# A change to a kernel

A Trainium2 kernel in raw Bass. Each change is traced through the code before it is run; then its result is given, and at the end why.

## The inputs

From the reference program:

~~~python
D_MODEL = 1024
BATCH = 1
SEQ = 1024
DEPTH = 1
DEC_BATCH = 1
DEC_SEQ = 1024
PAST_LEN = 128
MIX_WIDTH = D_MODEL
ATTN_WIDTH = MIX_WIDTH // 2
POOL_WIDTH = MIX_WIDTH - ATTN_WIDTH
HEAD_DIM = 64
N_HEADS = ATTN_WIDTH // HEAD_DIM
N_KV_HEADS = 2
GQA_GROUP = N_HEADS // N_KV_HEADS
KV_WIDTH = N_KV_HEADS * HEAD_DIM
ROT_PAIRS = HEAD_DIM // 4
ROPE_THETA = 10000.0
GRID_W = 64
Q_BLOCK = 128
POOL_WINDOWS = (2, 4, 8, 16)
N_POOL_GROUPS = len(POOL_WINDOWS)
POOL_GROUP_W = POOL_WIDTH // N_POOL_GROUPS
IN_WIDTH = ATTN_WIDTH + 2 * KV_WIDTH + POOL_WIDTH
N_EXPERTS = 16
CAPACITY_FACTOR = 2
D_FF = 2048
LN_EPS = 1e-5
RMS_EPS = 1e-6
ALPHA = (2.0 * DEPTH) ** 0.25
BETA = (8.0 * DEPTH) ** -0.25
kernel_name = "hybrid_attn_pool_ec_moe_encoder"
_drawn_inputs = setup_inputs
def setup_inputs(seed: int = 0) -> dict:
    key = jax.random.key(seed)
    ks = jax.random.split(key, 20)
    f32 = jnp.float32
    nrm = lambda k, shape, s: jax.random.normal(k, shape, f32) * s
    return {
        "x_prompt": jax.random.normal(ks[0], (BATCH, SEQ, D_MODEL), f32),
        "x_sample": jax.random.normal(ks[1], (DEC_BATCH, DEC_SEQ, D_MODEL), f32),
        "ln_in_g": 1.0 + nrm(ks[2], (D_MODEL,), 0.02),
        "ln_in_b": nrm(ks[3], (D_MODEL,), 0.02),
        "w_in": nrm(ks[4], (DEPTH, D_MODEL, IN_WIDTH), D_MODEL ** -0.5),
        "q_norm_g": 1.0 + nrm(ks[5], (DEPTH, HEAD_DIM), 0.02),
        "k_norm_g": 1.0 + nrm(ks[6], (DEPTH, HEAD_DIM), 0.02),
        "w_pool": nrm(ks[7], (DEPTH, N_POOL_GROUPS, POOL_GROUP_W, POOL_GROUP_W), POOL_GROUP_W ** -0.5),
        "pool_scale": 1.0 + nrm(ks[8], (DEPTH, POOL_WIDTH), 0.02),
        "w_out": nrm(ks[9], (DEPTH, MIX_WIDTH, D_MODEL), BETA * MIX_WIDTH ** -0.5),
        "ln1_g": 1.0 + nrm(ks[10], (DEPTH, D_MODEL), 0.02),
        "ln1_b": nrm(ks[11], (DEPTH, D_MODEL), 0.02),
        "w_router": nrm(ks[12], (DEPTH, D_MODEL, N_EXPERTS), D_MODEL ** -0.5),
        "w_gate": nrm(ks[13], (DEPTH, N_EXPERTS, D_MODEL, D_FF), D_MODEL ** -0.5),
        "w_up": nrm(ks[14], (DEPTH, N_EXPERTS, D_MODEL, D_FF), D_MODEL ** -0.5),
        "w_down": nrm(ks[15], (DEPTH, N_EXPERTS, D_FF, D_MODEL), BETA * D_FF ** -0.5),
        "ln2_g": 1.0 + nrm(ks[16], (DEPTH, D_MODEL), 0.02),
        "ln2_b": nrm(ks[17], (DEPTH, D_MODEL), 0.02),
    }
def setup_inputs(seed=0):
    import zlib
    import numpy as np
    out = dict(_drawn_inputs(seed))
    spreads = {}
    factors = {'ln_in_b': 2.867,
     'q_norm_g': 8.0,
     'k_norm_g': 8.0,
     'pool_scale': 7.677,
     'ln1_g': 2.688,
     'ln1_b': 2.755,
     'ln2_g': 2.855,
     'ln2_b': 2.874}
    for name, (base, spread) in spreads.items():
        noise = np.random.default_rng([zlib.crc32(name.encode()), seed]).standard_normal(out[name].shape)
        drawn = base * np.exp(spread * noise) if base else spread * noise
        out[name] = __import__('jax').numpy.asarray(drawn.astype(out[name].dtype))
    for name, factor in factors.items():
        out[name] = (out[name] * factor).astype(out[name].dtype)
    return out
~~~

## The kernel

This version passes the check below. Parts that the changes do not touch are left out, as marked.

~~~python
import numpy as np
from contextlib import ExitStack
import concourse.bass as bass
from concourse import mybir
def encoder_layer(nc, x, ln_in_g, ln_in_b, w_in, qk_gain, w_pool, pool_scale, w_out, ln1_g, ln1_b, w_router,
                  w_gate, w_up, w_down, ln2_g, ln2_b, rope_cos, rope_sin, pool_edge, eye, flip, out):
    f32, f32r, u32 = mybir.dt.float32, mybir.dt.float32r, mybir.dt.uint32
    ALU, ACT, AX = mybir.AluOpType, mybir.ActivationFunctionType, mybir.AxisListType
    P = 128
    TOK, D = x.shape
    GROUPS = 2
    SEQ = TOK // GROUPS
    KD = D // P
    HD = 64
    HEADS, KVH = 8, 2
# ... lines 16 to 23 left out
    CAP = 2 * SEQ // E
    LN_EPS, RMS_EPS, ALPHA = 1e-5, 1e-6, 2.0 ** 0.25
    TILES = TOK // P
    GT = SEQ // P
# ... lines 28 to 38 left out
    with ctx:
        def sem(name):
            return ctx.enter_context(nc.semaphore(name))
        def alloc(stack):
            return lambda name, shape, dt=f32: stack.enter_context(nc.sbuf_tensor(name, shape, dt))
        def palloc(stack):
            return lambda name, shape, dt=f32: stack.enter_context(nc.psum_tensor(name, shape, dt))
        def at(eng, value):
            return value if isinstance(value, int) else eng.snap(value)
        def steps(eng, n, body):
            body(0, True, False)
            with eng.Fori(1, n - 1) as i:
                body(i, False, False)
            body(n - 1, False, True)
        sb = alloc(ctx)
# ... lines 54 to 64 left out
        early = sb("early", [P, max(GT * (QC + 2 * HD), W_RING * D)])
        q_raw = early[:, 0:GT * QC].rearrange("p (t c) -> p t c", c=QC)
        k_raw = early[:, GT * QC:GT * (QC + HD)].rearrange("p (t c) -> p t c", c=HD)
        v_raw = early[:, GT * (QC + HD):GT * (QC + 2 * HD)].rearrange("p (t c) -> p t c", c=HD)
# ... lines 69 to 71 left out
        sb, pb = alloc(sa), palloc(sa)
# ... lines 73 to 84 left out
        sin_t = sb("sin_t", [P, TILES, HD])
        qkg = sb("qkg", [P, QKW])
        sq = sb("sq", [P, QKW])
        qn = sb("qn", [P, 2, QKW])
        rot = sb("rot", [P, QKW])
        xln = sb("xln", [P, 2, D])
        qkv = sb("qkv", [P, 2, KVH, KVC])
        ust = sb("ust", [P, 2, NW, 2 * P])
        ss = sb("ss", [P, 2, 16])
        rn = sb("rn", [P, 2, 16])
        ps_xt = [pb(f"ps_xt{i}", [P, KD, P]) for i in range(2)]
        ps_q = pb("ps_q", [P, AW])
        ps_kv = pb("ps_kv", [P, 512])
        ps_u = [pb(f"ps_u{i}", [P, 2, 2 * P]) for i in range(2)]
        sa.close()
        keep = ExitStack()
        sb = alloc(keep)
        SLOTS = KVH * GROUPS
        QH = HEADS // KVH
        PAIR_H = QH // 2
        mix_at = sb("mix_at", [P, KVH, PAIR_H, TOK])
        mix_pl = sb("mix_pl", [P, NW, TOK])
        sB = ExitStack()
        sb, pb = alloc(sB), palloc(sB)
        QB = 2 * P
        NQB = QH * SEQ // QB
        kd_h = sb("kd_h", [P, GT, P], f32r)
        kd_l = sb("kd_l", [P, GT, P], f32r)
        kt_h = sb("kt_h", [P, 2 * SEQ], f32r)
        kt_l = sb("kt_l", [P, 2 * SEQ], f32r)
# ... lines 115 to 120 stand in the diff
        o_hl = sb("o_hl", [P, 2, QB])
        at_tok = sb("at_tok", [P, GT, 2 * HD])
        nmax = sb("nmax", [P, 2])
        rsum = sb("rsum", [P, 2 * GT])
        rinv = sb("rinv", [P, 2 * GT])
        ident2 = sb("ident2", [P, HD])
        upad = sb("upad", [P, SEQ + 2 * PAD])
        win_a = sb("win_a", [P, SEQ + 2 * PAD])
        win_b = sb("win_b", [P, SEQ + 2 * PAD])
        edge_t = sb("edge_t", [P, NW, 2, PAD])
        wp_sb = sb("wp_sb", [P, NW, P])
        psc = sb("psc", [P, NW])
        ps_s = [pb(f"ps_s{i}", [P, SEQ]) for i in range(2)]
        ps_t = [pb(f"ps_t{i}", [P, 4, P]) for i in range(2)]
        ps_pv = pb("ps_pv", [P, 512])
        ps_m = pb("ps_m", [P, 4, P])
        sB.close()
        sc = ExitStack()
        sb, pb = alloc(sc), palloc(sc)
        KM = w_out.shape[0] // P
        wo_h = sb("wo_h", [P, KM, D], f32r)
        wo_l = sb("wo_l", [P, KM, D], f32r)
        wr_sb = sb("wr_sb", [P, KD, E])
        mx_h = sb("mx_h", [P, 2, KM, P], f32r)
        mx_l = sb("mx_l", [P, 2, KM, P], f32r)
        res = sb("res", [P, 2, D])
        hid = sb("hid", [P, 2, D])
        acc = sb("acc", [P, 2, D])
        ht = sb("ht", [P, KD, P])
        ps_o = [pb(f"ps_o{i}", [P, D]) for i in range(2)]
# ... lines 151 to 165 left out
        sb, pb = alloc(se), palloc(se)
# ... lines 167 to 194 left out
        HALF = SEQ // 2
# ... lines 196 to 228 left out
        f_const = sem("f_const")
        y_in = [sem(f"y_in{i}") for i in range(LN_SLOTS)]
        y_st = [sem(f"y_st{i}") for i in range(LN_SLOTS)]
        f_var, f_sd, f_centred = sem("f_var"), sem("f_sd"), sem("f_centred")
        f_ready = sem("f_ready")
        own_in = [sem(f"own_in{g}") for g in range(GROUPS)]
        own_done = [sem(f"own_done{g}") for g in range(GROUPS)]
        own_sum, own_var, own_sd, own_ready = sem("own_sum"), sem("own_var"), sem("own_sd"), sem("own_ready")
        own_st = [sem(f"own_st{g}") for g in range(GROUPS)]
        FBLK = F // FB
        KC = KD // 2
        NUP = 2 * FBLK
        NCHUNK = NUP + KF // 2
        GU = 3 * FBLK
        W_ROUND = 16 * (2 * NUP + KF // 2) // RING
        XR = GROUPS * KD // 4
        LN_STATS = {2: (0, 1, 2), 3: (3, 4, 5), 4: (6, 7)}
        LN_CENTRE = {5: (0, 1, 2), 6: (3, 4), 7: (5, 6, 7)}
        LN_SCALE = {5: (0, 1), 6: (2, 3), 7: (4, 5), 8: (6,), 9: (7,), 11: (8,), 12: (9, 10), 13: (11, 12),
                    14: (13, 14), 15: (15,)}
        def x_bank(n, start):
            if not start:
                return ps_x[:, :, :]
            return ps_y[n // 2][:, (n % 2) * 512:(n % 2 + 1) * 512].rearrange("p (k t) -> p k t", t=P)
        def used(e, c):
            if c < NUP:
                return gu_done, GU * e + 3 * (c // 2) + (3 if c % 2 else 1)
            return dn_done, (KF // 2) * e + (c - NUP) + 1
        def landed(e, c):
            return W_ROUND * e + 16 * (2 * (c // RING) + 2 if c < NUP else 2 * (NUP // RING) + (c - NUP) // RING + 1)
        stage_over = sem("stage_over")
        ident_ready = sem("ident_ready")
# ... lines 261 to 266 stand in the diff
        kt_full, kt_free = sem("kt_full"), sem("kt_free")
        u_in, m_ready, pm_done, pl_ready = sem("u_in"), sem("m_ready"), sem("pm_done"), sem("pl_ready")
        def stage_end(eng, n):
            eng.drain().then_inc(stage_over, 1)
            eng.wait_ge(stage_over, 5 * n)
        NSTEP = QH * GT
        k_turn_at = {7: (0, 0), 9: (0, 1), 23: (1, 0), 25: (1, 1)}
        q_turn_at = {3: 0, 5: 1}
        def before_step(t, last):
            found = []
            if t in k_turn_at and not last:
                found.append(("K", *k_turn_at[t]))
            if t < NSTEP and t % GT in q_turn_at and not (last and t // GT + 1 == QH):
                found.append(("Q", (t // GT + 1) % QH, q_turn_at[t % GT]))
            return found
        def after_step(t, start):
            pv = t // 2 - 1 if t % 2 == 0 else None
            add = (t - 3) // 2 if t % 2 == 1 else None
            back = (t - 4) // 2 if t % 2 == 0 else None
            if back is not None and (back // (NQB // QH)) % 2 == 0:
                back = None
            return tuple(None if b is not None and (b < 0 and start or b >= NQB) else b for b in (pv, add, back))
        def turns_of(last):
            found = []
            for t in range(NSTEP + (3 if last else 0)):
                found += before_step(t, last)
                _, add, back = after_step(t, False)
                found += [("add", add)] if add is not None else []
                found += [("back", back)] if back is not None else []
            return {what: n for n, what in enumerate(found)}
        turn_mid, turn_last = turns_of(False), turns_of(True)
        TURNS = len(turn_mid)
        first_turns = [("Q", 0, 0), ("Q", 0, 1)]
        TURN0 = len(first_turns) - 3
        def turn_no(s, last, what):
            return TURNS * s + TURN0 + (turn_last if last else turn_mid)[what]
        def q_turn(s, first, last, h):
            if h == 0:
                return len(first_turns) - 1 if first else turn_no(s - 1, False, ("Q", 0, 1))
            return turn_no(s, last, ("Q", h, 1))
# ... lines 307 to 324 left out
        def _(sp):
# ... lines 326 to 345 left out
            def load_k(s, first):
                rows = bass.ds(at(sp, s * SEQ), SEQ)
                if not first:
                    sp.wait_ge(k_split, 2 * s)
                sp.dma_start(k_raw[:, :, :], k_d[rows, :].rearrange("(t p) c -> p t c", p=P)).then_inc(k_in, 16)
            def load_v(s, first):
                rows = bass.ds(at(sp, s * SEQ), SEQ)
                if not first:
                    sp.wait_ge(v_split, s)
                sp.dma_start(v_raw[:, :, :], v_d[rows, :].rearrange("(t p) c -> p t c", p=P)).then_inc(v_in, 16)
            def load_q(s, first):
                rows = bass.ds(at(sp, s * SEQ), SEQ)
                if not first:
                    sp.wait_ge(q_split, QH * s)
                sp.dma_start(q_raw[:, :, :], q_d[rows, :].rearrange("(t p) c -> p t c", p=P)).then_inc(q_in, 16)
            def stage_a(b, first, last_b):
# ... lines 362 to 367 left out
                    load_q(0, True)
                    load_v(0, True)
                for hf in range(2):
                    j = 2 * b + hf
                    rows = [bass.ds(at(sp, j * (2 * P) + k * P), P)
                            for k in range(6 if not last_b else 4 - 2 * hf)]
                    for tt in range(2):
                        if not (last_b and hf == 1):
                            sp.wait_ge(xln_ready, 2 * j + 3 + tt)
                            sp.dma_start(xln_d[rows[2 + tt], :], xln[:, tt, :]).then_inc(xln_st[tt], 16)
                        if not last_b:
                            sp.dma_start(xin[:, tt, :], x[rows[4 + tt], :]).then_inc(x_in[tt], 16)
                    for tt in range(2):
                        sp.wait_ge(v_ready, 2 * j + tt + 1)
                        sp.wait_ge(roped, 2 * j + tt + 1)
                        sp.dma_start(q_t[:, rows[tt], :].rearrange("v p c -> p v c"),
                                     qkv[:, tt, :, 0:KVC - 2 * HD]).then_inc(q_st[tt], 16)
                        sp.dma_start(k_t[:, rows[tt], :].rearrange("v p c -> p v c"),
                                     qkv[:, tt, :, KVC - 2 * HD:KVC - HD]).then_inc(k_st[tt], 16)
                        sp.dma_start(v_t[:, rows[tt], :].rearrange("v p c -> p v c"),
                                     qkv[:, tt, :, KVC - HD:KVC]).then_inc(v_st[tt], 16)
            steps(sp, PAIRS // 2, stage_a)
            stage_end(sp, 1)
            for tt in range(2):
                sp.wait_ge(xln_st[tt], 16 * PAIRS)
                sp.wait_ge(q_st[tt], 16 * PAIRS)
                sp.wait_ge(k_st[tt], 16 * PAIRS)
                sp.wait_ge(v_st[tt], 16 * PAIRS)
                sp.wait_ge(u_st[tt], 8 * PAIRS)
            for dst, src in ((ident2[0:HD, :], eye[0:HD, 0:HD]), (ident2[HD:P, :], eye[0:HD, 0:HD]),
                             (edge_t[:, :, :, :], pool_edge.rearrange("p (w s n) -> p w s n", w=NW, s=2)),
# ... lines 399 to 410 stand in the diff
            for k in range(KM):
                if k >= W_RING:
                    sp.wait_ge(wo_lo, k - W_RING + 1)
                sp.dma_start(wo_raw[:, k % W_RING, :], w_out[k * P:(k + 1) * P, :]).then_inc(wo_in[k % W_RING], 16)
            for dst, src in ((wr_sb[:, :, :], w_router.rearrange("(k p) e -> p k e", p=P)),
                             (gain_b[:, 0, :], ln1_g), (gain_b[:, 1, :], ln1_b)):
                sp.dma_start(dst, src).then_inc(c_const, 16)
            stage_end(sp, 2)
            for k in range(2):
                sp.dma_start(res[:, k, :], xln_d[k * P:(k + 1) * P, :]).then_inc(res_in[k], 16)
            def stage_c(b, first, last_b):
                rows = [bass.ds(at(sp, (2 * b + k) * P), P) for k in range(2 if last_b else 4)]
                for sl in range(2):
                    i = 2 * b + sl
                    if not last_b:
                        sp.wait_ge(r_ready, 2 * i + 2)
                        sp.dma_start(res[:, sl, :], xln_d[rows[2 + sl], :]).then_inc(res_in[sl], 16)
                    sp.wait_ge(h_ready, i + 1)
                    sp.dma_start(h_d[rows[sl], :], hid[:, sl, :]).then_inc(h_st[sl], 16)
                    sp.wait_ge(acc_ready, i + 1)
                    sp.dma_start(acc_d[rows[sl], :], acc[:, sl, :]).then_inc(acc_st[sl], 16)
            steps(sp, TILES // 2, stage_c)
            for sl in range(2):
                sp.wait_ge(h_st[sl], 8 * TILES)
                sp.wait_ge(acc_st[sl], 8 * TILES)
            stage_end(sp, 3)
            sp.dma_start(flip_sb[:, :], flip).then_inc(flip_in, 16)
            for dst, src in ((gain_b[:, 0, :], ln2_g), (gain_b[:, 1, :], ln2_b)):
                sp.dma_start(dst, src).then_inc(f_const, 16)
            LN_MOVES = {8: [("in", 0), ("in", 1)], 9: [("in", 2), ("in", 3)], 10: [("in", 4), ("in", 5)],
# ... lines 441 to 455 left out
            def stage_e(e, first, last_e):
                ex = bass.ds(e, 1)
                for c in range(NCHUNK):
                    if not (first and c < RING):
                        sp.wait_ge(w_lo, NCHUNK * e + c - RING + 1)
                    if c < NUP:
                        j, kh = divmod(c, 2)
                        dst = w_raw[:, c % RING, :].rearrange("p (k u f) -> p k u f", k=KC, u=2)
                        for u, w in enumerate((w_gate, w_up)):
# ... lines 465 to 475 left out
            steps(sp, E, stage_e)
# ... lines 477 to 481 left out
        def _(pe):
# ... lines 483 to 492 left out
            def qkv_product(j, hf, tt, start):
# ... lines 494 to 496 left out
                for ps, c0, c1, done in ((ps_q, 0, AW, q_done), (ps_kv, AW, QKVW, kv_done)):
# ... lines 498 to 500 left out
                    for k in range(KD):
# ... lines 502 to 504 left out
                        t = slice(tt * P, (tt + 1) * P)
                        for n, (a, w) in enumerate(((xt_h, win_h), (xt_h, win_l), (xt_l, win_h))):
# ... lines 507 to 509 left out
            def u_product(j, hf, cp, start):
# ... lines 511 to 514 left out
                for c in range(2):
                    c0 = QKVW + (2 * cp + c) * P
                    for k in range(KD):
                        for n, (w, a) in enumerate(((win_h, xt_h), (win_h, xt_l), (win_l, xt_h))):
                            last = nc.tensor.matmul(ps_u[cp][:, c, :], w[:, k, c0:c0 + P], a[:, hf, k, :],
                                                    start=k == 0 and n == 0, stop=k == KD - 1 and n == 2)
                last.then_inc(u_done, 1)
            def stage_a(b, first, last_b):
                for hf in range(2):
                    j = 2 * b + hf
                    start = first and hf == 0
                    qkv_product(j, hf, 0, start)
                    u_product(j, hf, 0, start)
                    if not (last_b and hf == 1):
                        x_transposes(j + 1, False)
                    qkv_product(j, hf, 1, False)
                    u_product(j, hf, 1, start)
            pe.wait_ge(eye_in, 16)
            x_transposes(0, True)
            steps(pe, PAIRS // 2, stage_a)
            stage_end(pe, 1)
            pe.wait_ge(ident_ready, 1)
            def through_m(number, what, s):
                if what[0] == "K":
                    _, lo, r = what
                    src = (kd_h, kd_l)[lo]
                    pe.wait_ge(k_split, 2 * s + 2)
                else:
                    _, h, r = what
                    src = q_hl[:, h % 2, :, :]
                    pe.wait_ge(q_split, QH * s + h + 1)
                if not isinstance(number, int) or number > 0:
                    pe.wait_ge(m_free, number)
                for c in range(4):
                    last = nc.tensor.transpose(ps_m[:, c, :].bitcast(f32r), src[:, 4 * r + c, :], ident_r[:, :])
# ... lines 550 to 565 stand in the diff
                    pe.wait_ge(k_split, 2)
                else:
                    pe.wait_ge(k_hi, 1)
                for c in range(GT):
                    last = nc.tensor.transpose(ps_s[lo][:, c * P:(c + 1) * P].bitcast(f32r), (kd_h, kd_l)[lo][:, c, :],
                                               ident_r[:, :])
                last.then_inc(kt_full, 1)
            for n, what in enumerate(first_turns):
                through_m(n, what, 0)
            pe.wait_ge(kt_free, 2)
            scores(0, 0, 0, True, q_turn(0, True, False, 0))
# ... lines 577 to 584 stand in the diff
                    pe.wait_ge(exp_ready, NSTEP * s + t + 1)
                    for r in range(2):
                        if not (first and t == 0):
                            pe.wait_ge(pt_lo, 2 * (NSTEP * s + t) + r - 1)
                        for c in range(4):
                            k = 4 * r + c
                            last = nc.tensor.transpose(ps_t[r][:, c, :], prob[:, t % 2, k * P:(k + 1) * P], ident[:, :])
                        last.then_inc(t_done, 1)
                def values(b):
                    pe.wait_ge(pt_lo, 2 * (NSTEP * s + 2 * b + 2))
                    if b == 0:
                        pe.wait_ge(v_split, s + 1)
                    if not (first and b == 0):
                        pe.wait_ge(o_ready, NQB * s + b)
                    for k in range(GT):
                        for n, pt in enumerate((pt_h, pt_l)):
                            last = nc.tensor.matmul(ps_pv[:, 0:QB], v_hl[:, k, :], pt[:, b % 2, k, :],
                                                    start=k == 0 and n == 0, stop=k == GT - 1 and n == 1)
                    last.then_inc(pv_done, 1)
                def add_halves(b):
                    pe.wait_ge(o_ready, NQB * s + b + 1)
                    m_turn(("add", b))
                    for c in range(2):
                        last = nc.tensor.matmul(ps_m[:, c, 0:HD], o_hl[:, b % 2, c * P:(c + 1) * P], ident2[:, :],
                                                start=True, stop=True)
                    last.then_inc(m_full, 1)
                def back(b):
                    m_turn(("back", b))
                    for c in range(2):
                        i = (2 * b + c) % GT
                        last = nc.tensor.transpose(ps_m[:, c, :], at_tok[:, i, :], ident[:, :])
                    last.then_inc(m_full, 1)
                for t in range(NSTEP + (3 if last_s else 0)):
                    if t < NSTEP:
                        if t + 2 < NSTEP:
                            scores(s, t + 2, here, False, q_turn(s, first, last_s, (t + 2) // GT))
                        elif not last_s:
                            scores(s + 1, t + 2 - NSTEP, there, False, q_turn(s + 1, False, None, 0))
                        for what in before_step(t, last_s):
                            ahead = what[0] == "K" or what[1] == 0
                            through_m(turn_no(s, last_s, what), what, s + 1 if ahead else s)
                        transposes(t)
                    pv, add, bk = after_step(t, first)
                    if pv is not None:
                        values(pv)
                    if add is not None:
# ... lines 631 to 637 stand in the diff
                if n >= 2:
                    pe.wait_ge(pl_ready, n - 1)
                for c in range(SEQ // 512):
                    last = nc.tensor.matmul(ps_s[n % 2][:, c * 512:(c + 1) * 512], wp_sb[:, w, :],
                                            mix_pl[:, w, g * SEQ + c * 512:g * SEQ + (c + 1) * 512], start=True, stop=True)
                last.then_inc(pm_done, 1)
            stage_end(pe, 2)
            def out_proj(i, sl, c, start, first_tile):
                if c == 0:
                    pe.wait_ge(mx_lo, i + 1)
                if not start:
                    pe.wait_ge(r_ready, 2 * i - 3 + c)
                for k in range(KM):
                    if first_tile and c == 0:
                        pe.wait_ge(wo_lo, k + 1)
                    cols = slice(c * 512, (c + 1) * 512)
                    for n, (a, w) in enumerate(((mx_h, wo_h), (mx_h, wo_l), (mx_l, wo_h))):
                        last = nc.tensor.matmul(ps_o[sl][:, cols], a[:, sl, k, :], w[:, k, cols],
                                                start=k == 0 and n == 0, stop=k == KM - 1 and n == 2)
                last.then_inc(o_done, 1)
            def h_transposes(i, sl, start):
                pe.wait_ge(h_ready, i + 1)
                if not start:
                    pe.wait_ge(ht_ready, i)
                for k in range(KD):
                    last = nc.tensor.transpose(ps_ht[:, k, :], hid[:, sl, k * P:(k + 1) * P], ident[:, :])
                last.then_inc(ht_done, 1)
            def router(i, start):
                pe.wait_ge(ht_ready, i + 1)
                if not start:
# ... lines 668 to 719 left out
            def gate_up(e, j, kh, first):
# ... lines 721 to 724 left out
                for g in range(GROUPS):
                    n = GROUPS * j + g
                    tok = slice(g * CAP, (g + 1) * CAP)
# ... lines 728 to 730 left out
                    for kk in range(KC):
                        k = kh * KC + kk
                        for q, (a, w) in enumerate(((x_h, wh), (x_h, wl), (x_l, wh))):
                            last = nc.tensor.matmul(out_gu, a[:, k, tok], w[:, kk, :],
# ... lines 735 to 748 left out
            def stage_e(e, first, last_e):
# ... lines 750 to 755 left out
                for m in range(KF // 2):
# ... lines 757 to 762 left out
                    for kk, g in (((0, 0), (1, 0), (0, 1), (1, 1)) if own else ((0, 0), (0, 1), (1, 0), (1, 1))):
                        k = 2 * m + kk
                        tok = slice(g * CAP, (g + 1) * CAP)
                        for q, (a, w) in enumerate(((hh, w_h), (hh, w_l), (hl, w_h))):
                            for c2 in range(D // 512):
                                last = nc.tensor.matmul(
                                    ps_y[g][:, c2 * 512:(c2 + 1) * 512], a[:, k, tok],
# ... lines 770 to 779 left out
            steps(pe, E, stage_e)
        @block.scalar
        def _(act):
# ... lines 783 to 813 left out
            def stage_a(b, first, last_b):
                for hf in range(2):
                    j = 2 * b + hf
                    start = first and hf == 0
                    row = at(act, j * (2 * P))
# ... lines 819 to 827 left out
                    act.dma_start(ut_d[:, :, bass.ds(row, 2 * P)].rearrange("w p t -> p w t"),
# ... lines 829 to 840 left out
            steps(act, PAIRS // 2, stage_a)
# ... lines 842 to 852 left out
            def from_m(number, what, kt_at):
                act.wait_ge(m_full, number + 1)
                src = ps_m[:, :, :].rearrange("p c t -> p (c t)")
                if what[0] == "K":
                    _, lo, r = what
                    nc.scalar.activation((kt_h, kt_l)[lo][:, bass.ds(kt_at + r * 512, 512)], src, ACT.Copy).then_inc(m_free, 1)
                else:
                    _, h, r = what
                    last = nc.scalar.activation(qt_hl[:, h % 2, r * 512:(r + 1) * 512], src, ACT.Copy, scale=HD ** -0.5)
                    last.then_inc(m_free, 1)
            def exp(s, t, early):
# ... lines 864 to 866 left out
                i = t % (2 * GT)
                nc.scalar.activation(prob[:, t % 2, :], ps_s[t % 2][:, :], ACT.Exp, bias=nmax[:, t % 2:t % 2 + 1],
                                     accum_out=rsum[:, i:i + 1]).then_inc(exp_ready, 1)
            k_hi_copy()
            for lo in range(2):
                act.wait_ge(kt_full, lo + 1)
                nc.scalar.activation((kt_h, kt_l)[lo][:, 0:SEQ], ps_s[lo][:, :], ACT.Copy).then_inc(kt_free, 1)
            for n, what in enumerate(first_turns):
# ... lines 875 to 878 left out
            def stage_b(s, first, last_s):
                def hi(t):
                    b = t // 2
                    for r in range(2):
                        act.wait_ge(t_done, 2 * (NSTEP * s + t) + r + 1)
                        if t % 2 == 0 and r == 0 and not (first and b < 2):
                            act.wait_ge(pv_done, NQB * s + b - 1)
                        nc.scalar.activation(pt_h[:, b % 2, 4 * r:4 * r + 4, (t % 2) * P:(t % 2 + 1) * P],
                                             ps_t[r][:, :, :], ACT.Copy).then_inc(pt_hi, 1)
                there = at(act, ((s + 1) % 2) * SEQ)
                col = at(act, s * SEQ + (s // 2) * (2 * SEQ))
                col_before = 0 if first else at(act, s * SEQ - SEQ + ((s - 1) // 2) * (2 * SEQ))
                mix = mix_at.rearrange("p v j t -> p (v j t)")
                for t in range(NSTEP + (3 if last_s else 0)):
                    if t < NSTEP:
                        for what in before_step(t, last_s):
                            from_m(turn_no(s, last_s, what), what, there)
                        hi(t)
                        if t + 2 < NSTEP:
                            exp(s, t + 2, False)
                        elif not last_s:
                            exp(s + 1, t + 2 - NSTEP, False)
                    pv, add, bk = after_step(t, first)
                    if pv is not None:
                        act.wait_ge(pv_done, NQB * s + pv + 1)
                        nc.scalar.activation(o_hl[:, pv % 2, :], ps_pv[:, 0:QB], ACT.Copy).then_inc(o_ready, 1)
                        if pv == -1:
                            v_hi_copy(s, False)
                    if bk is not None:
                        act.wait_ge(m_full, turn_no(s, last_s, ("back", bk)) + 1)
                        pair, qb = divmod(bk % NQB, GT)
                        off = pair * TOK + (qb % (GT // 2)) * QB
                        nc.scalar.activation(mix[:, bass.ds((col if bk >= 0 else col_before) + off, QB)],
                                             ps_m[:, 0:2, :].rearrange("p c t -> p (c t)"), ACT.Copy).then_inc(m_free, 1)
            steps(act, SLOTS, stage_b)
            def mix_hi(i, sl, start):
                if not start:
                    act.wait_ge(o_done, 2 * i - 2)
                cols = bass.ds(at(act, i * P), P)
                nc.scalar.activation(mx_h[:, sl, 0:NW, :], mix_at.rearrange("p v j t -> p (v j) t")[:, :, cols], ACT.Copy)
                nc.scalar.activation(mx_h[:, sl, NW:KM, :], mix_pl[:, :, cols], ACT.Copy).then_inc(mx_hi, 1)
# ... lines 920 to 922 left out
            for n in range(GROUPS * NW):
# ... lines 924 to 926 left out
                nc.scalar.activation(mix_pl[:, w, g * SEQ:(g + 1) * SEQ], ps_s[n % 2][:, :], ACT.Identity,
# ... lines 928 to 935 left out
            def logit_copy(i):
                act.wait_ge(l_done, i + 1)
                nc.scalar.activation(logits[:, bass.ds(i, 1), :], ps_l[:, 0:E].unsqueeze(1), ACT.Copy).then_inc(l_ready, 1)
# ... lines 939 to 954 left out
            steps(act, TILES // 2, stage_c)
# ... lines 956 to 974 left out
            def stage_e(e, first, last_e):
# ... lines 976 to 981 left out
                def ln_deviation():
                    act.wait_ge(f_var, 2 * LN_QUARTER)
                    half = slice(0, 2 * LN_QUARTER)
# ... lines 985 to 992 left out
                def ln_means(q):
                    quarter = slice(LN_QUARTER * q, LN_QUARTER * (q + 1))
# ... lines 995 to 1002 left out
                def ln_roots(q):
                    quarter = slice(LN_QUARTER * q, LN_QUARTER * (q + 1))
# ... lines 1005 to 1026 left out
                for m in range(KF // 2):
# ... lines 1028 to 1032 left out
                    elif not last_e:
# ... lines 1034 to 1058 left out
                if not last_e:
                    act.wait_ge(dn_done, (KF // 2) * (e + 1))
                    for g in range(GROUPS):
                        if not first:
                            act.wait_ge(scat[g], 16 * e)
                        nc.scalar.activation(ysb[:, g, :], ps_y[g][:, :], ACT.Identity,
                                             scale=gate_w8[:, bass.ds(e + g * GOFF, 1)]).then_inc(y_ready, 1)
            steps(act, E, stage_e)
# ... lines 1067 to 1070 left out
        def _(dve):
# ... lines 1072 to 1138 left out
            steps(dve, PAIRS // 2, stage_a)
# ... lines 1140 to 1149 left out
            def row_max(s, t):
                dve.wait_ge(s_done, NSTEP * s + t + 1)
                nc.vector.reduce_max(nmax[:, t % 2:t % 2 + 1], ps_s[t % 2][:, :], axis=AX.X,
# ... lines 1153 to 1157 left out
            def stage_b(s, first, last_s):
                def lo(t):
                    b = t // 2
                    for r in range(2):
                        dve.wait_ge(pt_hi, 2 * (NSTEP * s + t) + r + 1)
                        cols = slice((t % 2) * P, (t % 2 + 1) * P)
                        nc.vector.tensor_tensor(pt_l[:, b % 2, 4 * r:4 * r + 4, cols], ps_t[r][:, :, :],
                                                pt_h[:, b % 2, 4 * r:4 * r + 4, cols].bitcast(f32), ALU.subtract).then_inc(pt_lo, 1)
                for t in range(NSTEP + (3 if last_s else 0)):
                    if t < NSTEP:
                        if t + 2 < NSTEP:
                            row_max(s, t + 2)
                        elif not last_s:
                            row_max(s + 1, t + 2 - NSTEP)
                        lo(t)
                        if t == 1 and not first:
                            v_lo_sub(s)
                    _, add, _ = after_step(t, first)
                    if add is not None:
                        h, i = (add % NQB) // (GT // 2), (2 * add) % GT
                        j = (2 * add) % (2 * GT)
                        nc.vector.reciprocal(rinv[:, j:j + 2], rsum[:, j:j + 2])
                        dve.drain()
                        dve.wait_ge(m_full, turn_no(s, last_s, ("add", add)) + 1)
                        nc.vector.tensor_tensor(at_tok[:, i:i + 2, (h % 2) * HD:(h % 2 + 1) * HD], ps_m[:, 0:2, 0:HD],
                                                rinv[:, j:j + 2].unsqueeze(2).to_broadcast([P, 2, HD]),
                                                ALU.mult).then_inc(m_free, 1)
            steps(dve, SLOTS, stage_b)
            def mix_lo(i, sl):
                cols = bass.ds(at(dve, i * P), P)
                dve.wait_ge(mx_hi, i + 1)
                nc.vector.tensor_tensor(mx_l[:, sl, 0:NW, :], mix_at.rearrange("p v j t -> p (v j) t")[:, :, cols],
                                        mx_h[:, sl, 0:NW, :].bitcast(f32), ALU.subtract)
                nc.vector.tensor_tensor(mx_l[:, sl, NW:KM, :], mix_pl[:, :, cols],
# ... lines 1192 to 1199 left out
            def stage_c(b, first, last_b):
                for sl in range(2):
# ... lines 1202 to 1209 left out
                    for c in range(2):
                        cols = slice(c * 512, (c + 1) * 512)
                        dve.wait_ge(o_done, 2 * i + c + 1)
                        nc.vector.scalar_tensor_tensor(hid[:, sl, cols], res[:, sl, cols], ALPHA, ps_o[sl][:, cols],
                                                       ALU.mult, ALU.add).then_inc(r_ready, 1)
                        dve.wait_ge(r_ready, 2 * i + c + 1)
                        nc.vector.bn_stats(bst[:, sl, c, :], hid[:, sl, cols])
# ... lines 1217 to 1225 left out
            steps(dve, TILES // 2, stage_c)
# ... lines 1227 to 1246 left out
            for r in range(CAP // 8):
                cols = slice(8 * r, 8 * r + 8)
                dve.drain()
                nc.vector.max(top_v[:, cols], aff[:, :])
                dve.drain()
                nc.vector.max_index(top_i[:, cols], top_v[:, cols], aff[:, :])
                if r < CAP // 8 - 1:
                    nc.vector.match_replace(aff[:, :], top_v[:, cols], aff[:, :], -1.0)
# ... lines 1255 to 1268 left out
            for g in range(GROUPS):
                last = nc.vector.scalar_tensor_tensor(idx_t[:, g * E:(g + 1) * E], b_at[:, g, :], float(g * SEQ + HALF),
                                                      idx_diff[:, g, :], ALU.add, ALU.add)
            last.then_inc(top_ready, 1)
            def x_lo_sub(e, n, start):
                g, r = divmod(n, KD // 4)
                dve.wait_ge(x_hi, XR * e + n + 1)
                dst = (slice(None), slice(4 * r, 4 * r + 4), slice(g * CAP, (g + 1) * CAP))
# ... lines 1277 to 1279 left out
            def stage_e(e, first, last_e):
# ... lines 1281 to 1297 left out
                def ln_scale(*tiles):
                    for i in tiles:
                        slot = ln_slot[i % LN_SLOTS]
                        if i in (0, 8, 12):
                            ln_inverse((0, 8, 12).index(i), slice(i, i + (8 if i == 0 else 4)))
# ... lines 1303 to 1323 left out
                for m in range(KF // 2):
# ... lines 1325 to 1329 left out
                    elif not last_e:
# ... lines 1331 to 1335 left out
            steps(dve, E, stage_e)
            for g in range(GROUPS):
                dve.wait_ge(own_in[g], 16)
                dve.wait_ge(own_done[g], 1)
                for c in range(2):
                    cols = slice(c * 512, (c + 1) * 512)
                    gate = gate_w8[:, g * GOFF + E - 1:g * GOFF + E]
                    nc.vector.scalar_tensor_tensor(ysb[:, g, cols], ps_y[g][:, cols], gate, ysb[:, g, cols],
                                                   ALU.mult, ALU.add).then_inc(own_sum, 1)
                    dve.wait_ge(own_sum, 2 * g + c + 1)
                    nc.vector.bn_stats(bst[:, g, c, :], ysb[:, g, cols])
# ... lines 1347 to 1357 left out
        def _(pool):
            pool.wait_ge(rope_in, 48)
            def stage_a(b, first, last_b):
                for hf in range(2):
                    j = 2 * b + hf
                    start = first and hf == 0
                    for tt in range(2):
# ... lines 1365 to 1372 left out
                        for s in range(2):
                            sn = sin_t[:, bass.ds(i, 1), :].rearrange("p t (a s c) -> p t a s c", s=2, c=16)[:, :, :, s, :]
# ... lines 1375 to 1377 left out
                        cs = cos_t[:, bass.ds(i, 1), :]
# ... lines 1379 to 1383 left out
                        for dst, c0, c1 in ((qkv[:, tt, :, 0:AW // KVH], 0, AW),
                                            (qkv[:, tt, :, AW // KVH:AW // KVH + HD], AW, QKW)):
                            last = nc.gpsimd.tensor_tensor(dst, qn[:, tt, c0:c1].rearrange("p (v c) -> p v c", v=KVH),
                                                           rot[:, c0:c1].rearrange("p (v c) -> p v c", v=KVH), ALU.add)
                        last.then_inc(roped, 1)
            steps(pool, PAIRS // 2, stage_a)
            stage_end(pool, 1)
            def split_q(n):
                s, h = divmod(n, QH)
                pool.wait_ge(q_in, 16 * s + 16)
                if n >= 2:
                    s2, h2 = divmod(n - 2, QH)
                    pool.wait_ge(m_full, q_turn(s2, s2 == 0, s2 == SLOTS - 1, h2) + 1)
# ... lines 1397 to 1399 left out
                nc.gpsimd.tensor_tensor(q_hl[:, n % 2, :, HD:P], q, q_hl[:, n % 2, :, 0:HD].bitcast(f32),
                                        ALU.subtract).then_inc(q_split, 1)
            def split_k(s):
# ... lines 1403 to 1405 left out
                else:
                    pool.wait_ge(m_full, turn_no(s - 2, False, ("K", 1, 1)) + 1)
# ... lines 1408 to 1413 left out
            def pool_window(n):
# ... lines 1415 to 1417 left out
                pool.dma_start(upad[:, PAD:PAD + SEQ], ut_d[w, :, g * SEQ:(g + 1) * SEQ]).then_inc(u_in, 16)
                pool.wait_ge(u_in, 16 * n + 16)
                src, n_in, width = upad, SEQ + 2 * PAD, 1
# ... lines 1421 to 1427 left out
                win = src[:, a:a + SEQ]
                for side, c in enumerate((slice(0, PAD), slice(SEQ - PAD, SEQ))):
# ... lines 1430 to 1433 left out
                nc.gpsimd.tensor_tensor(mix_pl[:, w, g * SEQ:(g + 1) * SEQ], win, upad[:, PAD:PAD + SEQ],
# ... lines 1435 to 1439 left out
            nc.gpsimd.memset(upad[:, PAD + SEQ:], 0.0)
            for n in range(2, SLOTS * QH):
                if n % QH == 2 and n // QH + 1 < SLOTS:
                    split_k(n // QH + 1)
# ... lines 1444 to 1456 left out
            steps(pool, TILES // 2, stage_c)
# ... lines 1458 to 1463 left out
            def gather(e, start):
                if not start:
                    pool.wait_ge(xt_d, XR * e)
                for g in range(GROUPS):
                    nc.gpsimd.tensor_copy(idx_g[:, g:g + 1], idx_t[:, bass.ds(e + g * GOFF, 1)])
                pool.drain()
                for g in range(GROUPS):
                    pool.indirect_dma_start(out=xg[:, g, :], out_offset=None, in_=h_d[:, :],
                                            in_offset=bass.IndirectOffsetOnAxis(ap=idx_g[:, g:g + 1], axis=0)
                                            ).then_inc(x_in_g[g], 16)
            def scatter(e):
                for g in range(GROUPS):
                    nc.gpsimd.tensor_copy(idx_e[:, g:g + 1], idx_t[:, bass.ds(e + g * GOFF, 1)])
# ... lines 1477 to 1480 left out
                for g in range(GROUPS):
                    pool.indirect_dma_start(out=acc_d[:, :], in_=ysb[:, g, :], in_offset=None,
                                            out_offset=bass.IndirectOffsetOnAxis(ap=idx_s[:, g:g + 1], axis=0),
# ... lines 1484 to 1491 left out
            steps(pool, E, stage_e)
# ... lines 1493 to 1496 left out
            for g in range(GROUPS):
                pool.indirect_dma_start(out=ysb[:, g, :], out_offset=None, in_=acc_d[:, :],
                                        in_offset=bass.IndirectOffsetOnAxis(ap=idx_g[:, g:g + 1], axis=0)
# ... lines 1500 to 1504 left out
            for g in range(GROUPS):
                pool.wait_ge(own_ready, g + 1)
                pool.indirect_dma_start(out=out[:, :], in_=ysb[:, g, :], in_offset=None,
                                        out_offset=bass.IndirectOffsetOnAxis(ap=idx_s[:, g:g + 1], axis=0)
# ... lines 1509 to 1511 left out
def lay_out(x_prompt, x_sample, ln_in_g, ln_in_b, w_in, q_norm_g, k_norm_g, w_pool, pool_scale, w_out,
# ... lines 1513 to 1515 left out
    rows = lambda v: np.ascontiguousarray(np.broadcast_to(v, (128, v.shape[-1])))
# ... lines 1517 to 1523 left out
    for g, w in enumerate((2, 4, 8, 16)):
# ... lines 1525 to 1529 left out
    return {
        "x": np.concatenate([x_prompt[0], x_sample[0]], axis=0),
        "ln_in_g": rows(ln_in_g), "ln_in_b": rows(ln_in_b), "w_in": w_in[0], "qk_gain": rows(gains),
        "w_pool": w_pool[0], "pool_scale": np.ascontiguousarray(pool_scale[0].reshape(4, 128).T), "w_out": w_out[0],
        "ln1_g": rows(ln1_g[0]), "ln1_b": rows(ln1_b[0]), "w_router": w_router[0],
        "w_gate": w_gate[0], "w_up": w_up[0], "w_down": w_down[0],
        "ln2_g": rows(ln2_g[0]), "ln2_b": rows(ln2_b[0]),
# ... lines 1537 to 1554 left out
~~~

## The check

Each version is built for the chip and then run in the instruction-level simulator with its race detector on. The run must end, and the outputs must be finite and agree with the reference within bounds. A version can fail by a data race, a semaphore race, a deadlock, NaN or inf, wrong values, a read of memory that it has not written, or a refusal by the build. The simulator fills memory that was never written with NaN and refuses most reads of bytes that still belong to an earlier tile. The race detector takes semaphore waits and drains, with what follows from them, as order. Queue order serves between TensorE's matmuls and transposes, except in the row-tile case below; on another engine it does not order a compute instruction's write after an earlier compute instruction's read, whatever the distance. It also counts as data races, when nothing orders them, two engines on one PSUM bank and 32-partition quadrant, reads included; two matmuls from different row tiles of one tiling mode into one bank and quadrant; and two Pool instructions in which different Q7 cores both read or both write the same 16 partitions, the cores being counted from each operand's start partition. A wait on an engine's compute instruction covers its earlier compute instructions. Most reads of SBUF or PSUM bytes last written under another tensor's name are refused, padding included.

## Change 1, to the kernel above

~~~diff
--- before.py
+++ after.py
@@ -115,6 +115,7 @@
         v_hl = sb("v_hl", [P, GT, P], f32r)
         q_hl = sb("q_hl", [P, 2, GT, P], f32r)
         qt_hl = sb("qt_hl", [P, 2, SEQ], f32r)
+        qt_up = sb("qt_up", [P, 2, SEQ], f32r)
         prob = sb("prob", [P, 2, SEQ])
         pt_h = sb("pt_h", [P, 2, GT, QB], f32r)
         pt_l = sb("pt_l", [P, 2, GT, QB], f32r)
@@ -261,6 +262,7 @@
         b_const, q_in, k_in, v_in = sem("b_const"), sem("q_in"), sem("k_in"), sem("v_in")
         k_hi, k_split, v_hi, v_split = sem("k_hi"), sem("k_split"), sem("v_hi"), sem("v_split")
         q_split = sem("q_split")
+        q_up = [sem(f"q_up{r}") for r in range(2)]
         s_done, max_ready, exp_ready, t_done = sem("s_done"), sem("max_ready"), sem("exp_ready"), sem("t_done")
         pt_hi, pt_lo, pv_done, o_ready = sem("pt_hi"), sem("pt_lo"), sem("pv_done"), sem("o_ready")
         m_full, m_free = sem("m_full"), sem("m_free")
@@ -399,12 +401,27 @@
                              (wp_sb[:, :, :], w_pool.rearrange("w c d -> c w d")),
                              (psc[:, :], pool_scale)):
                 sp.dma_start(dst, src).then_inc(b_const, 16)
-            def stage_b(s, first, last_s):
-                if not last_s:
+            def copy_up(s, h):
+                for r in range(2):
+                    if h:
+                        sp.wait_ge(m_free, turn_no(s, s == SLOTS - 1, ("Q", h, r)) + 1)
+                    elif s:
+                        sp.wait_ge(m_free, turn_no(s - 1, False, ("Q", 0, r)) + 1)
+                    else:
+                        sp.wait_ge(m_free, r + 1)
+                    sp.dma_start(qt_up[HD:P, h % 2, r * 512:(r + 1) * 512].bitcast(f32),
+                                 qt_hl[0:HD, h % 2, r * 512:(r + 1) * 512].bitcast(f32)).then_inc(q_up[r], 16)
+            copy_up(0, 0)
+            for s in range(SLOTS):
+                copy_up(s, 1)
+                if s + 1 < SLOTS:
                     load_k(s + 1, False)
                     load_v(s + 1, False)
                     load_q(s + 1, False)
-            steps(sp, SLOTS, stage_b)
+                copy_up(s, 2)
+                copy_up(s, 3)
+                if s + 1 < SLOTS:
+                    copy_up(s + 1, 0)
             sp.wait_ge(k_split, 2 * SLOTS)
             sp.wait_ge(v_split, SLOTS)
             sp.wait_ge(q_split, QH * SLOTS)
@@ -550,16 +567,21 @@
                 last.then_inc(m_full, 1)
             def scores(s, t, kt_at, early, q_number):
                 h = t // GT
-                keys = [bass.ds(at(pe, kt_at + c * 512), 512) for c in range(SEQ // 512)]
+                keys = [slice(kt_at + c * 512, kt_at + (c + 1) * 512) for c in range(SEQ // 512)]
+                tok = slice((t % GT) * P, (t % GT + 1) * P)
                 if t % GT == 0:
                     pe.wait_ge(m_free, q_number + 1)
                 if not early:
                     pe.wait_ge(exp_ready, NSTEP * s + t - 1)
-                q = qt_hl[:, h % 2, (t % GT) * P:(t % GT + 1) * P]
                 for c in range(SEQ // 512):
-                    cols = slice(c * 512, (c + 1) * 512)
-                    nc.tensor.matmul(ps_s[t % 2][:, cols], q, kt_h[:, keys[c]], start=True, stop=False)
-                    last = nc.tensor.matmul(ps_s[t % 2][:, cols], q, kt_l[:, keys[c]], start=False, stop=True)
+                    nc.tensor.matmul(ps_s[t % 2][:, c * 512:(c + 1) * 512], qt_hl[:, h % 2, tok], kt_h[:, keys[c]],
+                                     start=True, stop=False)
+                if t % (GT // 2) == 0:
+                    pe.wait_ge(q_up[(t % GT) // (GT // 2)], 16 * (QH * s + h + 1))
+                for c, q in enumerate((qt_hl, qt_up)):
+                    rows = slice(c * HD, (c + 1) * HD)
+                    last = nc.tensor.matmul(ps_s[t % 2][:, c * 512:(c + 1) * 512], q[rows, h % 2, tok], kt_l[rows, keys[c]],
+                                            start=False, stop=True)
                 last.then_inc(s_done, 1)
             for lo in range(2):
                 if lo:
@@ -577,8 +599,7 @@
             scores(0, 1, 0, True, None)
             pe.wait_ge(b_const, 80)
             def stage_b(s, first, last_s):
-                here = at(pe, (s % 2) * SEQ)
-                there = at(pe, ((s + 1) % 2) * SEQ)
+                here, there = (s % 2) * SEQ, ((s + 1) % 2) * SEQ
                 def m_turn(what):
                     pe.wait_ge(m_free, turn_no(s, last_s, what))
                 def transposes(t):
@@ -631,7 +652,8 @@
                         add_halves(add)
                     if bk is not None:
                         back(bk)
-            steps(pe, SLOTS, stage_b)
+            for s in range(SLOTS):
+                stage_b(s, s == 0, s == SLOTS - 1)
             for n in range(GROUPS * NW):
                 g, w = divmod(n, NW)
                 pe.wait_ge(m_ready, n + 1)
~~~

### Trace

1. The diff in order:
   - `qt_up`, a new SBUF tensor `[P, 2, SEQ]` f32r, 8 KiB per partition, allocated in `sB` before `prob`.
   - `q_up`, two new semaphores, one per half `r`.
   - SP: `steps(sp, SLOTS, stage_b)` becomes an unrolled loop. `copy_up` DMAs `qt_hl[0:HD]` to `qt_up[HD:P]`, around the old K, V and Q loads.
   - PE `scores`: key slices are constant. The `kt_h` products keep 128 rows. The `kt_l` products use 64 rows each, `qt_hl` rows 0-63 for c=0 and `qt_up` rows 64-127 for c=1, with waits on `q_up`.
   - PE: `here, there` become integers and stage B is unrolled over four values of `s`.

2. Do the values survive? `split_q` writes `q_hl[..., HD:P]` as q minus `q_hl[..., 0:HD]`. After the transposes `qt_hl` rows 0-63 are q_hi and rows 64-127 are q_lo. The old sum was (q_hi+q_lo)(k_hi+k_lo), provided `kt_h` and `kt_l` repeat themselves in both halves. The new sum keeps both k_hi products and q_hi·k_lo: c=0 reads k_lo in rows 0-63, c=1 reads it in rows 64-127 against copied q_hi. Only q_lo·k_lo goes, as in the three-term products elsewhere in the kernel. The lines filling `kd_l` are left out; its 128-column shape and the old use against both halves of q fit a repeated k_lo. The change in value is tiny.

3. Are the 64-row operands legal? Stationary and moving operands both start at partition 0 for c=0 and both at 64 for c=1, with 512 output columns in one bank. The Trainium skill's tensor engine page allows row positions at 0/32/64/96 matching the operands' starts. Legal as printed.

4. Can the two row tiles meet in one PSUM bank? `ps_s[i]` is `[P, 1024]` fp32, 4 KiB, two banks. c=0 (row tile 0) always goes to columns 0-511, c=1 (row tile 64) always to 512-1023. Each bank sees one 64-row position plus full-height matmuls, which are another tiling mode and share rows with it. The two `start=True` products are in separate banks, so neither clears the other's bits. `s_done` sits on c=1 only; the Trainium skill's tensor engine page says matmuls complete in program order, even when tiles run concurrently, so c=0 is covered.

5. Do the `m_free` numbers name the right turns? NSTEP=32, NQB=16, GT=8. For s=0, `copy_up(0,0)` waits 1 and 2, matching turns 0 and 1. In `turn_mid`, t=0 gives back -2, t=1 add -1, t=2 back -1, then t=3 gives Q(1,0) index 3. With TURN0 = 2-3 = -1, its number is 2, so the wait is for 3. Q(0,r) for the next slot appears at t=27 and 29 in `turn_mid`, and `turn_no(s - 1, False, ...)` looks there. For s=3, `turn_last` lacks Q(0,r), and SP asks it only for h=1..3. Each PE turn n waits `m_free >= n`, so increments by Act and DVE come one at a time and value n+1 means turn n is out.

6. Do the `q_up` counts agree? Copies run (0,0),(0,1),(0,2),(0,3),(1,0)...(3,3), each adding 16 to `q_up[r]`. PE waits 16*(4s+h+1): 16 for the first, 32 for (0,1), 80 for (1,0), 256 for (3,3). The waits fall at t%8 = 0 with r=0 and t%8 = 4 with r=1, and the tokens split 0-511 and 512-1023 the same way. In between, PE order carries the wait.

7. Could two copies be in flight on one semaphore, letting a wait be met by the wrong one? Copy (s,h+1) needs Q(h+1,0), transposed at step 8h+3. PE issues `scores(8h+5)` first there, past both waits of head h at 8h and 8h+4. So head h has landed on both semaphores before the next copy starts. For slot 0, step 2 runs `scores(4)` ahead of Q(1,0) at step 3. The suspicion closes.

8. Is the double buffer overwritten early? Head h+1 reuses the slot of head h-1. The last scores of h-1, t=8h-1, are issued at step 8h-3, before the Q(h+1) transposes at 8h+3. Act waits `m_full` for those before writing `qt_hl`; SP waits the following `m_free` before writing `qt_up`. The DMA's own read of `qt_hl` for head h-1 finished before PE passed its `q_up` waits, hence before the Act write. Both write-after-read cases are ordered.

9. Does SP's new order deadlock? `copy_up(0,1)` now stands ahead of `load_k(1)`. It needs Q(1,0) and Q(1,1) at steps 3 and 5, which need `q_split` 2, from splits standing before Pool's loop. By step 5 PE has asked for scores up to 7, all head 0. Then `load_k(1)` is issued and Pool's `split_k(1)` can run ahead of `split_q(2)`; K is needed by PE at t=7. `load_q(1)` waits `q_split >= 4`; `split_q(3)` waits for the Q(1,1) transpose, already out. `scores(8)` at step 6 needs `q_up` 32, issued before those loads.
   Middle trip s=1: `copy_up(1,1)` needs splits 4 and 5, both before n=6 where Pool wants `k_in` 48; `load_v(2)` needs `v_split` 2, made around t=0 and 1. Last trip s=3 makes no loads. No cycle among the printed waits.

10. Who fills `qt_up`? Only rows 64-127 are read, and only those are written, under that name, each half before its wait passes. Both DMA sides are bitcast to f32, so nothing is cast, and the bits were already stored by Act as f32r. The DMA engine page asks Pool for a cast, an accumulate or anything irregular, and this is a plain copy, so SP serves.

11. Does the 8 KiB shift hurt? `prob`, `pt_h` and the rest of `sB` move up. The early SP write to `wr_sb`, 64 KiB into the `sc` area, still falls inside `pt_h` (60-76 KiB now, 52-68 before), so the same waits matter. `qt_up` at 44-52 KiB lies under `wo_l`; its last PE read precedes the last adds of DVE's stage B. The `sB` tensors with `mix_at` and `mix_pl` come to about 177 KiB per partition; the base allocations are partly left out, so no total can be formed. Space remains a residual risk.

12. The riskiest new access is the `qt_up` read in row tile 64, closed by `pe.wait_ge(q_up[...], 16 * (QH * s + h + 1))` on separate semaphores per half, with the bank split by c. No fault follows from the printed lines. The forecast is a pass, with unseen space and the f32r DMA producer as what remains open.

Verdict before the run: it passes the check (chance of passing: 77 in 100).

### Result

The version passed the check. It also gave the right result on a Trainium2 chip.

## Why change 1 passed

A near version failed with a semaphore race:

~~~text
SemaphoreRace: PE (I-2377) waits for semaphore $193 q_up >= 16, which can be met by SP (I-310) (incremented it to 16) and also by SP (I-312) (incremented it to 32): on hardware the wait may pass after either.
~~~

From that version to this one:

~~~diff
--- before.py
+++ after.py
@@ -262,5 +262,6 @@
         b_const, q_in, k_in, v_in = sem("b_const"), sem("q_in"), sem("k_in"), sem("v_in")
         k_hi, k_split, v_hi, v_split = sem("k_hi"), sem("k_split"), sem("v_hi"), sem("v_split")
-        q_split, q_up = sem("q_split"), sem("q_up")
+        q_split = sem("q_split")
+        q_up = [sem(f"q_up{r}") for r in range(2)]
         s_done, max_ready, exp_ready, t_done = sem("s_done"), sem("max_ready"), sem("exp_ready"), sem("t_done")
         pt_hi, pt_lo, pv_done, o_ready = sem("pt_hi"), sem("pt_lo"), sem("pv_done"), sem("o_ready")
@@ -410,5 +411,5 @@
                         sp.wait_ge(m_free, r + 1)
                     sp.dma_start(qt_up[HD:P, h % 2, r * 512:(r + 1) * 512].bitcast(f32),
-                                 qt_hl[0:HD, h % 2, r * 512:(r + 1) * 512].bitcast(f32)).then_inc(q_up, 16)
+                                 qt_hl[0:HD, h % 2, r * 512:(r + 1) * 512].bitcast(f32)).then_inc(q_up[r], 16)
             copy_up(0, 0)
             for s in range(SLOTS):
@@ -577,5 +578,5 @@
                                      start=True, stop=False)
                 if t % (GT // 2) == 0:
-                    pe.wait_ge(q_up, 16 * (2 * (QH * s + h) + 1 + (t % GT) // (GT // 2)))
+                    pe.wait_ge(q_up[(t % GT) // (GT // 2)], 16 * (QH * s + h + 1))
                 for c, q in enumerate((qt_hl, qt_up)):
                     rows = slice(c * HD, (c + 1) * HD)
~~~

The riskiest place is the semaphore on which PE learns that a copied half of `qt_up` has landed. `copy_up` issues the r=0 and r=1 DMAs with only `m_free` waits between them, so both can be in flight at once.

In the near version both added 16 to one `q_up`. PE's `>= 16` could then be met by SP I-310 or by I-312; these are likely the two halves of the first head. The DMA skill page gives the chip rule: two in-flight DMAs on one semaphore can fill the count before the awaited one has fully landed, so each in-flight slot needs its own. The near version was not run on a chip.

Here `.then_inc(q_up[r], 16)` with `q_up[(t % GT) // (GT // 2)]` keeps the halves apart. Within one half, successive heads are ordered. The copy for head h+1 waits on `m_free` for a transpose that PE issues at step 8h+3 or 8h+5, after `scores(8h+5)`, and so after both `q_up` waits of head h, at t = 8h and 8h+4. The count 16*(4s+h+1) therefore runs 16, 32, ... 256 with one copy outstanding per semaphore.

The trace in hindsight. The forecast was right. Step 7 decided it: it asked whether two copies could be in flight on one semaphore and closed that with the order of scores and transposes; step 6 supplied the counts. Recounted and confirmed: Q(1,0) is turn 2, the last wait is 256, and `qt_up` sits at 44-52 KiB of `sB`.

Step 2 relied on left-out lines for the repeated k_lo, step 9 for the first splits and the `k_in` count, and step 11 for the base allocations. The pass settles the doubts about space, the f32r producer of `qt_up`, and the SP order. The chip run agrees with the row-tile reading in steps 3 and 4.

To carry over. When a change sends a copy as several DMAs that may be in flight together and a wait counts only some of them, give each its own semaphore, and check that the next DMA on that semaphore is issued only after the consumer has passed its wait for the previous one, or after the increments which that wait counts.
